# A change to a kernel

A Trainium2 kernel in Tile for eight cores. Each change is traced through the code before it is run; then its result is given, and at the end why.

## The inputs

From the reference program:

~~~python
D_MODEL = 1024
BATCH = 1
SEQ = 1024
DEPTH = 1
DEC_BATCH = 1
DEC_SEQ = 1024
PAST_LEN = 128
HEAD_DIM = 64
HEADS_PER_GROUP = 4
ATTN_PATTERNS = ((128, 1), (512, 4), (2048, 16))
N_ATTN_HEADS = HEADS_PER_GROUP * len(ATTN_PATTERNS)
ATTN_WIDTH = N_ATTN_HEADS * HEAD_DIM
ATTN_OUT_WIDTH = HEADS_PER_GROUP * HEAD_DIM
ROPE_DIM = HEAD_DIM // 4
ROPE_THETA = 500000.0
POOL_WINDOWS = (2, 4, 8, 16)
POOL_WIDTH = D_MODEL // 2
POOL_GROUP = POOL_WIDTH // len(POOL_WINDOWS)
IN_WIDTH = POOL_WIDTH + 3 * ATTN_WIDTH
D_FF = -(-8 * D_MODEL // (3 * 256)) * 256
BLOCK_Q = 64
NORM_EPS = 1e-6
kernel_name = "gated_pool_dilated_attn_encoder"
_drawn_inputs = setup_float32
def setup_float32(seed: int = 0) -> dict:
    key = jax.random.key(0)
    ks = jax.random.split(key, 18)
    f32 = jnp.float32
    def dense(k, shape, fan_in):
        return jax.random.normal(k, shape, f32) * (fan_in ** -0.5)
    def gain(k, shape):
        return 1.0 + 0.05 * jax.random.normal(k, shape, f32)
    return {
        "x_prompt": jax.random.normal(ks[0], (BATCH, SEQ, D_MODEL), f32),
        "x_sample": jax.random.normal(ks[1], (DEC_BATCH, DEC_SEQ, D_MODEL), f32),
        "norm_mix": gain(ks[2], (DEPTH, D_MODEL)),
        "w_in": dense(ks[3], (DEPTH, D_MODEL, IN_WIDTH), D_MODEL),
        "pool_maps": dense(ks[4], (DEPTH, len(POOL_WINDOWS), POOL_GROUP, POOL_GROUP), POOL_GROUP),
        "pool_scale": gain(ks[5], (DEPTH, POOL_WIDTH)),
        "w_up_pool": dense(ks[6], (DEPTH, POOL_WIDTH, D_MODEL), POOL_WIDTH),
        "w_up_attn": dense(ks[7], (DEPTH, ATTN_OUT_WIDTH, D_MODEL), ATTN_OUT_WIDTH),
        "w_gate": dense(ks[8], (DEPTH, D_MODEL, 2 * D_MODEL), D_MODEL),
        "b_gate": 0.02 * jax.random.normal(ks[9], (DEPTH, 2 * D_MODEL), f32),
        "w_out": dense(ks[10], (DEPTH, D_MODEL, D_MODEL), D_MODEL),
        "norm_ffn": gain(ks[11], (DEPTH, D_MODEL)),
        "w_ffn_gate": dense(ks[12], (DEPTH, D_MODEL, D_FF), D_MODEL),
        "w_ffn_up": dense(ks[13], (DEPTH, D_MODEL, D_FF), D_MODEL),
        "w_ffn_down": dense(ks[14], (DEPTH, D_FF, D_MODEL), D_FF),
        "norm_final": gain(ks[15], (D_MODEL,)),
    }
def setup_float32(seed=0):
    import zlib
    import numpy as np
    out = dict(_drawn_inputs(seed))
    spreads = {}
    factors = {'b_gate': 8.0}
    for name, (base, spread) in spreads.items():
        noise = np.random.default_rng([zlib.crc32(name.encode()), seed]).standard_normal(out[name].shape)
        drawn = base * np.exp(spread * noise) if base else spread * noise
        out[name] = __import__('jax').numpy.asarray(drawn.astype(out[name].dtype))
    for name, factor in factors.items():
        out[name] = (out[name] * factor).astype(out[name].dtype)
    return out
def setup_inputs():
    return {k: jnp.asarray(v).astype(jnp.bfloat16) for k, v in setup_float32(0).items()}
~~~

## The kernel

This version passes the check below.

~~~python
import numpy as np
import ml_dtypes
import concourse.bass as bass
from concourse import mybir
from concourse.kernels.custom_comms.mesh import (
    tile_mesh_allgather_device,
    tile_mesh_alltoall_device,
)
BF = mybir.dt.bfloat16
F32 = mybir.dt.float32
ACT = mybir.ActivationFunctionType
ALU = mybir.AluOpType
GROUPS = [list(range(8))]
EPS = 1e-6
NEG = -1e30
def input_shard_spec():
    return {}
def _tables():
    half = 8
    inv = (500000.0 ** (-np.arange(half, dtype=np.float32) / half)).astype(np.float32)
    ang = np.arange(1024, dtype=np.float32)[:, None] * inv[None, :]
    cos, sin = np.cos(ang).T, np.sin(ang).T
    c = np.ones((128, 1024), np.float32)
    s = np.zeros((128, 1024), np.float32)
    rot = np.zeros((128, 128), np.float32)
    for b in (0, 64):
        c[b : b + 8] = cos
        c[b + 8 : b + 16] = cos
        s[b : b + 8] = sin
        s[b + 8 : b + 16] = sin
        for e in range(8):
            rot[b + e + 8, b + e] = -1.0
            rot[b + e, b + e + 8] = 1.0
    q = np.arange(128)[:, None]
    k = np.arange(256)[None, :]
    mid = np.where((k >= q) & (k <= q + 128), 0.0, NEG)
    first = np.where(np.abs(k - q) <= 64, 0.0, NEG)
    last = np.where(np.abs(k - 128 - q) <= 64, 0.0, NEG)
    k2 = np.arange(128)[None, :]
    m2 = np.where((q % 2) == (k2 % 2), 0.0, NEG)
    ident = np.eye(128)
    pos = np.arange(1024)
    icnt = np.zeros((4, 1024), np.float32)
    for i, w in enumerate((2, 4, 8, 16)):
        lo = np.clip(pos - w // 2, 0, 1024)
        hi = np.clip(pos + w // 2, 0, 1024)
        icnt[i] = 1.0 / (hi - lo).astype(np.float32)
    bf = ml_dtypes.bfloat16
    return (
        ident.astype(bf),
        np.concatenate([rot, mid, first, last, m2], axis=1).astype(bf),
        np.concatenate([c, s], axis=1).astype(bf),
        icnt,
    )
def kernel(tc, ins, outs):
    nc = tc.nc
    pid = nc.partition_id()
    E = mybir.EngineType
    with tc.manual_schedule(engines={E.PE, E.SP, E.Activation, E.DVE}):
        _body(tc, nc, pid, ins, outs)
def _body(tc, nc, pid, ins, outs):
    hh = pid & 3
    seq = pid >> 2
    idn_np, pack_np, cs_np, icnt_np = _tables()
    idn_d = nc.inline_tensor(idn_np)
    pack_d = nc.inline_tensor(pack_np)
    cs_d = nc.inline_tensor(cs_np)
    icnt_d = nc.inline_tensor(icnt_np)
    w_in = ins["w_in"][0]
    xs_d = (ins["x_prompt"][0], ins["x_sample"][0])
    with (
        tc.sbuf_pool(name="const", bufs=1) as cp,
        tc.sbuf_pool(name="act", bufs=1) as ap,
        tc.sbuf_pool(name="work", bufs=2) as wp,
        tc.sbuf_pool(name="wring", bufs=1) as rp,
        tc.tile_pool(name="dram", bufs=1, space=bass.MemoryType.DRAM) as dp,
        tc.psum_pool(name="ps", bufs=1) as pp,
    ):
        def bank(tag, dt=F32, shape=(128, 512)):
            return pp.tile(list(shape), dt, name="ps" + tag, tag=tag, bufs=2)
        def wtile(nm):
            return rp.tile([128, 4096], BF, name=nm, tag="wring", bufs=7)
        e_ctx = tc.sbuf_pool(name="early", bufs=1)
        ep = e_ctx.__enter__()
        warm = cp.tile([128, 1], F32, name="warm")
        nc.vector.memset(warm[:], 0.0)
        nc.scalar.activation(warm[:], warm[:], ACT.Exp)
        x_seq = [ep.tile([128, 2, 1024], BF, name=f"x_seq{i}", tag=f"X{i}") for i in range(4)]
        is_a = seq < 1
        is_b = seq > 0
        def load_x(i):
            src = [x[256 * i : 256 * i + 256, :].rearrange("(t p) f -> p t f", p=128) for x in xs_d]
            nc.sync.dma_start(x_seq[i][:], src[0], cond=is_a, bounds_check="skip_entire_dma")
            nc.sync.dma_start(x_seq[i][:], src[1], cond=is_b, bounds_check="skip_entire_dma")
        wqkv = ep.tile([128, 8, 9, 64], BF, name="wqkv", tag="W")
        wq_src = w_in[:, 512:2816].rearrange(
            "(kt p) (t g hd e) -> p kt t g (hd e)", p=128, t=3, g=3, hd=4
        )
        col = hh * 64
        def wq_load(sl, t, g):
            nc.sync.dma_start(wqkv[:, :, sl, :], wq_src[:, :, t, g, bass.ds(col, 64)])
        load_x(0)
        idn = cp.tile([128, 128], BF, name="idn")
        nc.sync.dma_start(idn[:], idn_d[:, :])
        ident = idn[:, 0:128]
        vrow = cp.tile([32, 128], BF, name="vrow")
        nc.sync.dma_start(vrow[0:8, :], ins["norm_mix"][0].rearrange("(m p) -> m p", p=128))
        nc.sync.dma_start(vrow[8:16, :], ins["norm_ffn"][0].rearrange("(m p) -> m p", p=128))
        nc.sync.dma_start(vrow[16:32, :], ins["b_gate"][0].rearrange("(m p) -> m p", p=128))
        load_x(1)
        for g in range(3):
            wq_load(6 + g, 2, g)
        load_x(2)
        load_x(3)
        wq_load(2, 0, 2)
        wq_load(3, 1, 2)
        pack = cp.tile([128, 1024 + 0], BF, name="pack")
        nc.sync.dma_start(pack[:], pack_d[:, :])
        rotm = pack[:, 0:128]
        m_mid, m_first, m_last = (pack[:, 128 + 256 * i : 384 + 256 * i] for i in range(3))
        m2 = pack[:, 896:1024]
        cs = ep.tile([128, 2048], BF, name="cs")
        nc.sync.dma_start(cs[:], cs_d[:, :])
        wq_load(0, 0, 0)
        wq_load(1, 0, 1)
        wq_load(4, 1, 0)
        wq_load(5, 1, 1)
        wpool = ep.tile([128, 8, 128], BF, name="wpool")
        nc.sync.dma_start(
            wpool[:],
            w_in.rearrange("(kt p) c -> p kt c", p=128)[:, :, bass.ds(hh * 128, 128)],
        )
        xo = ap.tile([128, 2, 1024], BF, name="xo")
        for a in range(2):
            nc.sync.dma_start(xo[:, a, :], xs_d[a][bass.ds(pid * 128, 128), :])
        icnt = ep.tile([128, 1024], F32, name="icnt")
        nc.sync.dma_start(icnt[:], icnt_d[bass.ds(hh, 1), :].partition_broadcast(128))
        wg_src = ins["w_gate"][0].rearrange("(kt p) c -> p kt c", p=128)
        wg = []
        def load_wg(i):
            t = wtile("wg")
            nc.sync.dma_start(
                t[:].rearrange("p (kt c) -> p kt c", kt=8), wg_src[:, :, 512 * i : 512 * i + 512]
            )
            wg.append(t)
        load_wg(0)
        pmap = ep.tile([128, 128], BF, name="pmap")
        nc.sync.dma_start(
            pmap[:],
            ins["pool_maps"][0].rearrange("g c d -> (g c) d")[bass.ds(hh * 128, 128), :],
        )
        pscale = cp.tile([128, 1], BF, name="pscale")
        nc.sync.dma_start(
            pscale[:], ins["pool_scale"].rearrange("o (c u) -> (o c) u", u=1)[bass.ds(hh * 128, 128), :]
        )
        load_wg(1)
        load_wg(2)
        load_wg(3)
        wup = wtile("wup")
        nc.sync.dma_start(
            wup[:].rearrange("p (kt c) -> p kt c", kt=4),
            ins["w_up_pool"][0].rearrange("(kt p) c -> p kt c", p=128),
        )
        wua = ap.tile([128, 2, 1024], BF, name="wua")
        nc.sync.dma_start(wua[:], ins["w_up_attn"][0].rearrange("(kt p) c -> p kt c", p=128))
        wo_src = ins["w_out"][0].rearrange("(kt p) c -> p kt c", p=128)
        wo = []
        for i in range(2):
            t = wtile("wo")
            nc.sync.dma_start(
                t[:].rearrange("p (kt c) -> p kt c", kt=8), wo_src[:, :, 512 * i : 512 * i + 512]
            )
            wo.append(t)
        gfin = cp.tile([128, 1024], BF, name="gfin")
        nc.sync.dma_start(gfin[:], ins["norm_final"][:].unsqueeze(0).partition_broadcast(128))
        neghalf = cp.tile([128, 1], F32, name="neghalf")
        nc.gpsimd.memset(neghalf[:], -0.5)
        def rstd(ss_ap):
            v = wp.tile([128, 1], F32, name="rv", tag="rv", bufs=4)
            r = wp.tile([128, 1], F32, name="rr", tag="rr", bufs=4)
            nc.gpsimd.tensor_scalar(v[:], ss_ap, 1.0 / 1024, EPS, op0=ALU.mult, op1=ALU.add)
            nc.gpsimd.tensor_tensor(r[:], v[:], neghalf[:], op=ALU.pow)
            return r
        def sumsq(x_ap, dst):
            junk = wp.tile([128, 1024], BF, name="junk", tag="junk", bufs=2)
            nc.scalar.activation(junk[:, 0 : x_ap.shape[1]], x_ap, ACT.Square, accum_out=dst)
        def diag_of(r):
            d = wp.tile([128, 128], BF, name="diag", tag="diag", bufs=3)
            nc.vector.tensor_scalar(d[:], ident, r[:], None, op0=ALU.mult)
            return d
        def scaled_T(x_ap, d, gT, dst):
            for q in range(2):
                ps = bank("A", F32, (128, 4, 128))
                for kt in range(4):
                    c0 = 128 * (4 * q + kt)
                    nc.tensor.matmul(ps[:, kt, :], lhsT=x_ap[:, c0 : c0 + 128], rhs=d[:], start=True, stop=True)
                nc.vector.tensor_tensor(
                    dst[:, 4 * q : 4 * q + 4, :], ps[:],
                    gT[:, 4 * q : 4 * q + 4].unsqueeze(2).to_broadcast([128, 4, 128]), op=ALU.mult,
                )
        hT = ep.tile([128, 8, 1024], BF, name="hT")
        hO = ap.tile([128, 8, 256], BF, name="hO")
        vtok = ep.tile([128, 8, 3, 64], BF, name="vtok")
        vd = dp.tile([1024, 3, 64], BF, name="vd")
        ss_all = cp.tile([128, 12], F32, name="ss_all")
        gv = cp.tile([128, 32], F32, name="gv")
        gmT, gfT = gv[:, 0:8], gv[:, 8:16]
        bgh = gv[:, 16:32]
        q01 = ep.tile([128, 1024], BF, name="q01")
        k01 = ep.tile([128, 1024], BF, name="k01")
        q2 = ep.tile([64, 1024], BF, name="q2")
        k2 = ep.tile([64, 1024], BF, name="k2")
        def norm_start(i):
            src = x_seq[i // 2][:, i % 2, :] if i < 8 else xo[:, i - 8, :]
            sumsq(src, ss_all[:, i : i + 1])
            return src, diag_of(rstd(ss_all[:, i : i + 1]))
        def vproj(i):
            pv = bank("B")
            for kt in range(8):
                nc.tensor.matmul(
                    pv[:, 0:192], lhsT=hT[:, kt, i * 128 : i * 128 + 128], rhs=wqkv[:, kt, 6:9, :],
                    start=kt == 0, stop=kt == 7,
                )
            nc.scalar.copy(vtok[:, i], pv[:, 0:192].rearrange("p (g e) -> p g e", g=3))
        rope_pending = []
        def qk_mm(hf, c):
            s0 = (0, 4, 2)[c]
            sl = slice(512 * hf, 512 * hf + 512)
            ps = bank("M")
            for kt in range(8):
                nc.tensor.matmul(
                    ps[:], lhsT=wqkv[:, kt, s0 : s0 + 2, :].rearrange("p a e -> p (a e)"), rhs=hT[:, kt, sl],
                    start=kt == 0, stop=kt == 7,
                )
            qb = ep.tile([128, 512], BF, name="qb", tag="qb", bufs=2)
            nc.scalar.copy(qb[:], ps[:])
            rope_pending.append((hf, c, qb))
        def rope():
            hf, c, qb = rope_pending.pop(0)
            sl = slice(512 * hf, 512 * hf + 512)
            pr = bank("C")
            nc.tensor.matmul(pr[:], lhsT=rotm, rhs=qb[:], start=True, stop=True)
            t1 = ep.tile([128, 512], BF, name="t1", tag="t1", bufs=2)
            t2 = ep.tile([128, 512], BF, name="t2", tag="t2", bufs=2)
            nc.gpsimd.tensor_tensor(t1[:], qb[:], cs[:, sl], op=ALU.mult)
            nc.vector.tensor_tensor(t2[:], pr[:], cs[:, 1024 + 512 * hf : 1536 + 512 * hf], op=ALU.mult)
            if c == 2:
                nc.vector.tensor_tensor(q2[:, sl], t1[0:64], t2[0:64], op=ALU.add)
                nc.vector.tensor_tensor(k2[:, sl], t1[64:128], t2[64:128], op=ALU.add)
            else:
                nc.vector.tensor_tensor((q01, k01)[c][:, sl], t1[:], t2[:], op=ALU.add)
        vflat = vd[:].rearrange("n g e -> n (g e)")
        def vstore(hf):
            nc.gpsimd.dma_start(
                vflat[512 * hf : 512 * hf + 512, :].rearrange("(t p) c -> p t c", p=128),
                vtok[:, 4 * hf : 4 * hf + 4].rearrange("p t g e -> p t (g e)"),
            )
        st = norm_start(0)
        gps = bank("B", BF, (128, 1024))
        nc.tensor.transpose(gps[:, 0:32], vrow[:], ident[0:32, 0:32])
        nc.vector.tensor_copy(gv[:, 0:16], gps[:, 0:16])
        nc.vector.tensor_scalar(bgh, gps[:, 16:32], 0.5, None, op0=ALU.mult)
        after = {
            5: [lambda: qk_mm(0, 2)],
            6: [rope, lambda: qk_mm(0, 0)],
            7: [rope, lambda: qk_mm(0, 1)],
        }
        for i in range(8):
            src, d = st
            if i < 7:
                st = norm_start(i + 1)
            scaled_T(src, d, gmT, hT[:, :, i * 128 : i * 128 + 128])
            if i > 0:
                vproj(i - 1)
            if i == 4:
                vstore(0)
            for fn in after.get(i, ()):
                fn()
        st = norm_start(8)
        rope()
        vproj(7)
        vstore(1)
        v0 = ep.tile([128, 7, 64], BF, name="v0")
        nc.gpsimd.tensor_copy(v0[0:64], vtok[64:128, 0:7, 0, :])
        nc.gpsimd.tensor_copy(v0[64:128], vtok[0:64, 1:8, 0, :])
        v1 = ep.tile([128, 4, 2, 64], BF, name="v1")
        for b in range(2):
            nc.gpsimd.dma_start(
                v1[:, :, b, :], vd[512 * b : 512 * b + 512, 1, :].rearrange("(p r) e -> p r e", r=4)
            )
        v2 = ep.tile([128, 8, 64], BF, name="v2")
        nc.gpsimd.dma_start(v2[:], vd[:, 2, :].rearrange("(i c) e -> i c e", c=8))
        qk_mm(1, 2)
        src, d = st
        scaled_T(src, d, gmT, hO[:, :, 0:128])
        st = norm_start(9)
        rope()
        qk_mm(1, 0)
        src, d = st
        scaled_T(src, d, gmT, hO[:, :, 128:256])
        rope()
        qk_mm(1, 1)
        u = ep.tile([128, 1024], F32, name="u", tag="X1")
        ones = ep.tile([128, 512], BF, name="ones")
        nc.gpsimd.memset(ones[:], 1.0)
        cum = ep.tile([128, 1048], F32, name="cum", tag="X0")
        nc.gpsimd.memset(cum[:, 0:9], 0.0)
        pscale_f = cp.tile([128, 1], F32, name="pscale_f")
        nc.gpsimd.tensor_copy(pscale_f[:], pscale[:])
        def pool_mm(hf):
            ps = bank("M")
            for kt in range(8):
                nc.tensor.matmul(
                    ps[:], lhsT=wpool[:, kt, :], rhs=hT[:, kt, 512 * hf : 512 * hf + 512],
                    start=kt == 0, stop=kt == 7,
                )
            nc.scalar.copy(u[:, 512 * hf : 512 * hf + 512], ps[:])
        def pool_scan(hf):
            nc.vector.tensor_tensor_scan(
                cum[:, 9 + 512 * hf : 521 + 512 * hf], ones[:], u[:, 512 * hf : 512 * hf + 512],
                initial=0.0 if hf == 0 else cum[:, 520:521], op0=ALU.mult, op1=ALU.add,
            )
        pool_mm(0)
        rope()
        pool_mm(1)
        pool_scan(0)
        pool_scan(1)
        nc.gpsimd.tensor_copy(cum[:, 1033:1041], cum[:, 1032:1033].to_broadcast([128, 8]))
        w2 = nc.s_assert_within(
            ((hh & 1) + 1) * (((hh >> 1) * 3) + 1), 1, 8,
            skip_runtime_bounds_check_because="a power of two picked by two bits of the core index",
        )
        w2c = nc.s_assert_within(8 - w2, 0, 7, skip_runtime_bounds_check_because="w2 is 1 to 8")
        df = ep.tile([128, 1024], F32, name="df", tag="X2")
        pooled = ep.tile([128, 1024], BF, name="pooled")
        nc.gpsimd.tensor_tensor(
            df[:], cum[:, bass.ds(w2 + 8, 1024)], cum[:, bass.ds(w2c, 1024)], op=ALU.subtract
        )
        nc.gpsimd.tensor_tensor(df[:], df[:], icnt[:], op=ALU.mult)
        nc.gpsimd.tensor_tensor(pooled[:], df[:], u[:], op=ALU.subtract)
        mixp = ep.tile([128, 8, 128], BF, name="mixp")
        def pool_map(hf):
            ps = bank("M")
            nc.tensor.matmul(ps[:], lhsT=pmap[:], rhs=pooled[:, 512 * hf : 512 * hf + 512], start=True, stop=True)
            nc.scalar.activation(
                mixp[:, 4 * hf : 4 * hf + 4, :].rearrange("p t c -> p (t c)"), ps[:], ACT.Copy, scale=pscale_f[:]
            )
        th = ap.tile([128, 16, 256], BF, name="th")
        ga = ap.tile([128, 8, 256], BF, name="ga")
        pmx = ap.tile([128, 8, 128], BF, name="pmx")
        def gate(m):
            wv = wg[m // 4][:].rearrange("p (kt c) -> p kt c", kt=8)
            ps = bank("M")
            for kt in range(8):
                nc.tensor.matmul(
                    ps[:, 0:256], lhsT=wv[:, kt, 128 * (m % 4) : 128 * (m % 4) + 128], rhs=hO[:, kt, :],
                    start=kt == 0, stop=kt == 7,
                )
            nc.scalar.activation(th[:, m, :], ps[:, 0:256], ACT.Tanh, bias=bgh[:, m : m + 1], scale=0.5)
        def a_up(m):
            wupv = wup[:].rearrange("p (kt c) -> p kt c", kt=4)
            pmv = pmx[:].rearrange("p (a g) t -> p g a t", a=2)
            ps = bank("M")
            for kt in range(4):
                nc.tensor.matmul(
                    ps[:, 0:256], lhsT=wupv[:, kt, 128 * m : 128 * m + 128], rhs=pmv[:, kt],
                    start=kt == 0, stop=kt == 3,
                )
            nc.vector.scalar_tensor_tensor(
                ga[:, m, :], th[:, m, :], 1.0, ps[:, 0:256], op0=ALU.add, op1=ALU.mult
            )
        og = [ep.tile([128, 8, 66], F32, name=f"og{g}") for g in range(3)]
        jobs = []
        q2v = q2[:].rearrange("e (i c) -> e c i", c=8)
        k2v = k2[:].rearrange("e (i c) -> e c i", c=8)
        for c in range(8):
            jobs.append((2, c, q2v[:, c], k2v[:, c], m2, [v2[:, c, :]]))
        q1v = q01[64:128, :].rearrange("e (j r) -> e r j", r=4)
        k1v = k01[64:128, :].rearrange("e (j r) -> e r j", r=4)
        for r in range(4):
            for b in range(2):
                jobs.append(
                    (1, r * 2 + b, q1v[:, r, 128 * b : 128 * b + 128], k1v[:, r, :], (m_first, m_last)[b],
                     [v1[:, r, 0, :], v1[:, r, 1, :]])
                )
        for i in range(8):
            q_ap = q01[0:64, 128 * i : 128 * i + 128]
            if i == 0:
                jobs.append((0, i, q_ap, k01[0:64, 0:256], m_first, [vtok[:, 0, 0, :], vtok[:, 1, 0, :]]))
            elif i == 7:
                jobs.append((0, i, q_ap, k01[0:64, 768:1024], m_last, [vtok[:, 6, 0, :], vtok[:, 7, 0, :]]))
            else:
                jobs.append(
                    (0, i, q_ap, k01[0:64, 128 * i - 64 : 128 * i + 192], m_mid, [v0[:, i - 1, :], v0[:, i, :]])
                )
        pes, pTs = {}, {}
        po_now = [None]
        def at_S(j):
            g, t, q_ap, k_ap, mask, _ = jobs[j]
            n = mask.shape[1]
            ps = bank("B")
            nc.tensor.matmul(ps[:, 0:n], lhsT=q_ap, rhs=k_ap, start=True, stop=True)
            sm = ep.tile([128, 256], F32, name="sm", tag="sm", bufs=3)
            nm = og[g][:, t, 65:66]
            nc.vector.tensor_tensor_reduce(
                sm[:, 0:n], ps[:, 0:n], mask, scale=-0.125, scalar=1e38, op0=ALU.add, op1=ALU.min, accum_out=nm
            )
            pe = ep.tile([128, 256], BF, name="pe", tag="pe", bufs=3)
            nc.scalar.activation(
                pe[:, 0:n], sm[:, 0:n], ACT.Exp, bias=nm, scale=-1.0, accum_out=og[g][:, t, 64:65]
            )
            pes[j] = pe
        def at_T(j):
            n = len(jobs[j][5])
            pe = pes.pop(j)
            tp = bank("A", BF, (128, 8, 128))
            for i in range(n):
                nc.tensor.transpose(tp[:, i, :], pe[:, 128 * i : 128 * i + 128], ident)
            pT = ep.tile([128, 2, 128], BF, name="pT", tag="pT", bufs=3)
            nc.vector.tensor_copy(pT[:, 0:n, :], tp[:, 0:n, :])
            pTs[j] = pT
        def at_AV(j):
            g, t, _, _, _, vs = jobs[j]
            pT = pTs.pop(j)
            if j % 4 == 0:
                po_now[0] = bank("C", F32, (128, 4, 64))
            po = po_now[0]
            for i, v in enumerate(vs):
                nc.tensor.matmul(po[:, j % 4, :], lhsT=pT[:, i, :], rhs=v, start=i == 0, stop=i == len(vs) - 1)
            if j % 4 == 3:
                nc.scalar.copy(og[g][:, t - 3 : t + 1, 0:64], po[:])
        scr = [None, dp.tile([1024, 66], F32, name="scr1"), dp.tile([1024, 66], F32, name="scr2")]
        tg = [og[0], ep.tile([128, 8, 66], F32, name="t1g"), ep.tile([128, 8, 66], F32, name="t2g")]
        def to_tokens(g):
            if g == 2:
                nc.gpsimd.dma_start(scr[2][:].rearrange("(i c) e -> i c e", c=8), og[2][:])
            else:
                s1v = scr[1][:].rearrange("(b p r) e -> p r b e", b=2, r=4)
                o1v = og[1][:].rearrange("p (r b) e -> p r b e", b=2)
                for b in range(2):
                    nc.gpsimd.dma_start(s1v[:, :, b, :], o1v[:, :, b, :])
            nc.gpsimd.dma_start(tg[g][:], scr[g][:].rearrange("(t p) e -> p t e", p=128))
        m12 = ep.tile([128, 8, 66], F32, name="m12")
        def combine(eng, xs, out_nm, out_den, out_o, n, last):
            nc.vector.tensor_tensor(out_nm, xs[0][2], xs[1][2], op=ALU.min)
            w = wp.tile([128, 2, 8], F32, name="cw", tag="cw", bufs=2)
            for i in range(2):
                eng.tensor_tensor(w[:, i, 0:n], out_nm, xs[i][2], op=ALU.subtract)
            nc.scalar.activation(w[:, :, 0:n], w[:, :, 0:n], ACT.Exp)
            dd = wp.tile([128, 2, 8], F32, name="cd", tag="cd", bufs=2)
            for i in range(2):
                eng.tensor_tensor(dd[:, i, 0:n], w[:, i, 0:n], xs[i][1], op=ALU.mult)
            eng.tensor_tensor(out_den, dd[:, 0, 0:n], dd[:, 1, 0:n], op=ALU.add)
            if last:
                nc.vector.reciprocal(out_den, out_den)
                for i in range(2):
                    eng.tensor_tensor(w[:, i, 0:n], w[:, i, 0:n], out_den, op=ALU.mult)
            big = ep.tile([128, 2, 8, 64], F32, name="big", tag="big", bufs=2)
            for i in range(2):
                eng.tensor_tensor(
                    big[:, i, 0:n], xs[i][0], w[:, i, 0:n].unsqueeze(2).to_broadcast([128, n, 64]), op=ALU.mult
                )
            eng.tensor_tensor(out_o, big[:, 0, 0:n], big[:, 1, 0:n], op=ALU.add)
        def parts_of(t, lo, hi):
            return (t[:, lo:hi, 0:64], t[:, lo:hi, 64], t[:, lo:hi, 65])
        mrg = ep.tile([128, 8, 64], BF, name="mrg")
        fin = ep.tile([128, 2, 8], F32, name="fin")
        def pre_merge():
            combine(
                nc.gpsimd, [parts_of(tg[1], 0, 8), parts_of(tg[2], 0, 8)],
                m12[:, :, 65], m12[:, :, 64], m12[:, :, 0:64], 8, False,
            )
        def merge(hf):
            lo, hi = 4 * hf, 4 * hf + 4
            combine(
                nc.vector, [parts_of(tg[0], lo, hi), parts_of(m12, lo, hi)],
                fin[:, 0, lo:hi], fin[:, 1, lo:hi], mrg[:, lo:hi, :], 4, True,
            )
        gates = list(range(16))
        NJ = len(jobs)
        fill = {}
        for j in range(NJ + 3):
            if j < NJ:
                at_S(j)
            if 0 <= j - 2 < NJ:
                at_T(j - 2)
            if 0 <= j - 3 < NJ:
                at_AV(j - 3)
            if j == 10:
                to_tokens(2)
            if j == 18:
                to_tokens(1)
            if j == 3:
                pool_map(0)
            elif j == 4:
                pool_map(1)
                tile_mesh_alltoall_device(tc, pmx[:], mixp[:], replica_groups=GROUPS)
            elif j % 3 != 2 and len(gates) > 2:
                gate(gates.pop(0))
            if j == NJ:
                pre_merge()
        merge(0)
        merge(1)
        mrv = ap.tile([128, 8, 64], BF, name="mrv")
        tile_mesh_alltoall_device(tc, mrv[:], mrg[:], replica_groups=GROUPS)
        e_ctx.__exit__(None, None, None)
        l_ctx = tc.sbuf_pool(name="late", bufs=1, reuse_waits="tile")
        lp = l_ctx.__enter__()
        fg_src = ins["w_ffn_gate"][0].rearrange("(kt p) c -> p kt c", p=128)
        fu_src = ins["w_ffn_up"][0].rearrange("(kt p) c -> p kt c", p=128)
        fgu = []
        for j in range(11):
            t = wtile("fgu")
            tv = t[:].rearrange("p (u kt c) -> p u kt c", u=2, kt=8)
            nc.sync.dma_start(tv[:, 0], fg_src[:, :, 256 * j : 256 * j + 256])
            nc.sync.dma_start(tv[:, 1], fu_src[:, :, 256 * j : 256 * j + 256])
            fgu.append(tv)
        fd_src = ins["w_ffn_down"][0].rearrange("(ft p) c -> p ft c", p=128)
        fd = []
        for j in range(6):
            n = 4 if j < 5 else 2
            t = lp.tile([128, n, 1024], BF, name=f"fd{j}")
            nc.sync.dma_start(t[:], fd_src[:, 4 * j : 4 * j + n, :])
            fd.append(t)
        for m in gates:
            gate(m)
        for m in range(8):
            a_up(m)
        mT = ap.tile([128, 2, 256], BF, name="mT")
        tp = bank("A", BF, (128, 8, 128))
        for a in range(2):
            for kt in range(2):
                nc.tensor.transpose(
                    tp[:, kt * 2 + a, :],
                    mrv[:, 4 * a + 2 * kt : 4 * a + 2 * kt + 2, :].rearrange("p s e -> p (s e)"),
                    ident,
                )
        nc.vector.tensor_copy(mT[:].rearrange("p k t -> p (k t)"), tp[:, 0:4, :].rearrange("p a t -> p (a t)"))
        mixT = lp.tile([128, 8, 256], BF, name="mixT")
        for m in range(8):
            ps = bank("MC"[m % 2])
            for kt in range(2):
                nc.tensor.matmul(
                    ps[:, 0:256], lhsT=wua[:, kt, 128 * m : 128 * m + 128], rhs=mT[:, kt, :],
                    start=kt == 0, stop=kt == 1,
                )
            gb = wp.tile([128, 256], BF, name="gb", tag="gb", bufs=3)
            nc.vector.scalar_tensor_tensor(
                gb[:], th[:, 8 + m, :], 1.0, ps[:, 0:256], op0=ALU.add, op1=ALU.mult
            )
            nc.vector.tensor_tensor(mixT[:, m, :], gb[:], ga[:, m, :], op=ALU.add)
        x2 = lp.tile([128, 2, 1024], F32, name="x2")
        x2b = lp.tile([128, 2, 1024], BF, name="x2b")
        h2T = lp.tile([128, 8, 256], BF, name="h2T")
        sf = cp.tile([128, 2, 3], F32, name="sf")
        dg = []
        for a in range(2):
            for hf in range(2):
                ps = bank("MC"[hf])
                wv = wo[hf][:].rearrange("p (kt c) -> p kt c", kt=8)
                for kt in range(8):
                    nc.tensor.matmul(
                        ps[:], lhsT=mixT[:, kt, 128 * a : 128 * a + 128], rhs=wv[:, kt, :],
                        start=kt == 0, stop=kt == 7,
                    )
                sl = slice(512 * hf, 512 * hf + 512)
                nc.vector.scalar_tensor_tensor(
                    x2[:, a, sl], ps[:], 0.5, xo[:, a, sl], op0=ALU.mult, op1=ALU.add
                )
                nc.gpsimd.tensor_copy(x2b[:, a, sl], x2[:, a, sl])
                sumsq(x2[:, a, sl], sf[:, a, hf : hf + 1])
            nc.vector.tensor_tensor(sf[:, a, 2:3], sf[:, a, 0:1], sf[:, a, 1:2], op=ALU.add)
            dg.append(diag_of(rstd(sf[:, a, 2:3])))
        actT = lp.tile([128, 22, 256], BF, name="actT")
        def ffn_block(f, t0, t1):
            n = t1 - t0
            tv = fgu[f // 2]
            cl = slice(128 * (f % 2), 128 * (f % 2) + 128)
            pg = bank("MC"[f % 2])
            for w in range(2):
                for kt in range(8):
                    nc.tensor.matmul(
                        pg[:, 256 * w : 256 * w + n], lhsT=tv[:, w, kt, cl], rhs=h2T[:, kt, t0:t1],
                        start=kt == 0, stop=kt == 7,
                    )
            sg = wp.tile([128, 256], BF, name="sg", tag="sg", bufs=3)
            nc.scalar.activation(sg[:, 0:n], pg[:, 0:n], ACT.Silu)
            nc.vector.tensor_tensor(actT[:, f, t0:t1], pg[:, 256 : 256 + n], sg[:, 0:n], op=ALU.mult)
        scaled_T(x2b[:, 0, :], dg[0], gfT, h2T[:, :, 0:128])
        for f in range(3):
            ffn_block(f, 0, 128)
        scaled_T(x2b[:, 1, :], dg[1], gfT, h2T[:, :, 128:256])
        for f in range(3):
            ffn_block(f, 128, 256)
        for f in range(3, 22):
            ffn_block(f, 0, 256)
        for a in range(2):
            x3 = lp.tile([128, 1024], F32, name="x3", tag="x3", bufs=1)
            xg = lp.tile([128, 1024], F32, name="xg", tag="xg", bufs=1)
            y = wp.tile([128, 1024], BF, name="y", tag="y", bufs=2)
            s3 = wp.tile([128, 3], F32, name="s3", tag="s3", bufs=2)
            for hf in range(2):
                ps = bank("MC"[hf])
                for f in range(22):
                    nc.tensor.matmul(
                        ps[:], lhsT=actT[:, f, 128 * a : 128 * a + 128],
                        rhs=fd[f // 4][:, f % 4, 512 * hf : 512 * hf + 512],
                        start=f == 0, stop=f == 21,
                    )
                sl = slice(512 * hf, 512 * hf + 512)
                nc.vector.tensor_tensor(x3[:, sl], ps[:], x2[:, a, sl], op=ALU.add)
                sumsq(x3[:, sl], s3[:, hf : hf + 1])
                nc.gpsimd.tensor_tensor(xg[:, sl], x3[:, sl], gfin[:, sl], op=ALU.mult)
            nc.vector.tensor_tensor(s3[:, 2:3], s3[:, 0:1], s3[:, 1:2], op=ALU.add)
            r = rstd(s3[:, 2:3])
            nc.scalar.activation(y[:, 0:512], xg[:, 0:512], ACT.Copy, scale=r[:])
            nc.vector.tensor_scalar(y[:, 512:1024], xg[:, 512:1024], r[:], None, op0=ALU.mult)
            for hf in range(2):
                sl = slice(512 * hf, 512 * hf + 512)
                every = wtile("every")
                ev = every[:].rearrange("p (r f) -> p r f", r=8)
                tile_mesh_allgather_device(tc, ev, y[:, sl], "R p f -> S p R f", replica_groups=GROUPS)
                nc.sync.dma_start(
                    outs[a][0].rearrange("(r p) f -> p r f", p=128)[:, :, sl], ev,
                    cond=pid < 1, bounds_check="skip_entire_dma",
                )
        l_ctx.__exit__(None, None, None)
~~~

## The check

Each version is built for the chip and then run in the instruction-level simulator with its race detector on. The run must end, and the outputs must be finite and agree with the reference within bounds. A version can fail by a data race, a semaphore race, a deadlock, NaN or inf, wrong values, a read of memory that it has not written, or a refusal by the build. The simulator fills memory that was never written with NaN and refuses most reads of bytes that still belong to an earlier tile. Tile gives a tile its slot at its first write; tiles of one tag take their slots in the order in which the code first writes them, while other ready work may be reordered; a deadlock over slots is found when the kernel is built.

## Change 1, to the kernel above

~~~diff
--- before.py
+++ after.py
@@ -84,66 +84,54 @@
         ep = e_ctx.__enter__()
         warm = cp.tile([128, 1], F32, name="warm")
         nc.vector.memset(warm[:], 0.0)
-        nc.scalar.activation(warm[:], warm[:], ACT.Exp)
         x_seq = [ep.tile([128, 2, 1024], BF, name=f"x_seq{i}", tag=f"X{i}") for i in range(4)]
-        is_a = seq < 1
-        is_b = seq > 0
-        def load_x(i):
-            src = [x[256 * i : 256 * i + 256, :].rearrange("(t p) f -> p t f", p=128) for x in xs_d]
-            nc.sync.dma_start(x_seq[i][:], src[0], cond=is_a, bounds_check="skip_entire_dma")
-            nc.sync.dma_start(x_seq[i][:], src[1], cond=is_b, bounds_check="skip_entire_dma")
+        def load_x(x):
+            for i in range(4):
+                nc.sync.dma_start(x_seq[i][:], x[256 * i : 256 * i + 256, :].rearrange("(t p) f -> p t f", p=128))
+        with tc.If(seq < 1) as arm:
+            load_x(xs_d[0])
+        with arm.Else():
+            load_x(xs_d[1])
         wqkv = ep.tile([128, 8, 9, 64], BF, name="wqkv", tag="W")
         wq_src = w_in[:, 512:2816].rearrange(
             "(kt p) (t g hd e) -> p kt t g (hd e)", p=128, t=3, g=3, hd=4
         )
         col = hh * 64
-        def wq_load(sl, t, g):
-            nc.sync.dma_start(wqkv[:, :, sl, :], wq_src[:, :, t, g, bass.ds(col, 64)])
-        load_x(0)
+        def wq_load(eng, sl, t, g):
+            eng.dma_start(wqkv[:, :, sl, :], wq_src[:, :, t, g, bass.ds(col, 64)])
         idn = cp.tile([128, 128], BF, name="idn")
-        nc.sync.dma_start(idn[:], idn_d[:, :])
+        nc.scalar.dma_start(idn[:], idn_d[:, :])
         ident = idn[:, 0:128]
         vrow = cp.tile([32, 128], BF, name="vrow")
-        nc.sync.dma_start(vrow[0:8, :], ins["norm_mix"][0].rearrange("(m p) -> m p", p=128))
-        nc.sync.dma_start(vrow[8:16, :], ins["norm_ffn"][0].rearrange("(m p) -> m p", p=128))
-        nc.sync.dma_start(vrow[16:32, :], ins["b_gate"][0].rearrange("(m p) -> m p", p=128))
-        load_x(1)
+        nc.scalar.dma_start(vrow[0:8, :], ins["norm_mix"][0].rearrange("(m p) -> m p", p=128))
         for g in range(3):
-            wq_load(6 + g, 2, g)
-        load_x(2)
-        load_x(3)
-        wq_load(2, 0, 2)
-        wq_load(3, 1, 2)
-        pack = cp.tile([128, 1024 + 0], BF, name="pack")
+            wq_load(nc.scalar, 6 + g, 2, g)
+        nc.scalar.dma_start(vrow[8:16, :], ins["norm_ffn"][0].rearrange("(m p) -> m p", p=128))
+        nc.scalar.dma_start(vrow[16:32, :], ins["b_gate"][0].rearrange("(m p) -> m p", p=128))
+        nc.scalar.activation(warm[:], warm[:], ACT.Exp)
+        wq_load(nc.sync, 2, 0, 2)
+        wq_load(nc.sync, 3, 1, 2)
+        pack = cp.tile([128, 1024], BF, name="pack")
         nc.sync.dma_start(pack[:], pack_d[:, :])
         rotm = pack[:, 0:128]
         m_mid, m_first, m_last = (pack[:, 128 + 256 * i : 384 + 256 * i] for i in range(3))
         m2 = pack[:, 896:1024]
         cs = ep.tile([128, 2048], BF, name="cs")
         nc.sync.dma_start(cs[:], cs_d[:, :])
-        wq_load(0, 0, 0)
-        wq_load(1, 0, 1)
-        wq_load(4, 1, 0)
-        wq_load(5, 1, 1)
+        wq_load(nc.sync, 0, 0, 0)
+        wq_load(nc.sync, 1, 0, 1)
+        wq_load(nc.sync, 4, 1, 0)
+        wq_load(nc.sync, 5, 1, 1)
+        xo = ap.tile([128, 2, 1024], BF, name="xo")
+        for a in range(2):
+            nc.sync.dma_start(xo[:, a, :], xs_d[a][bass.ds(pid * 128, 128), :])
         wpool = ep.tile([128, 8, 128], BF, name="wpool")
         nc.sync.dma_start(
             wpool[:],
             w_in.rearrange("(kt p) c -> p kt c", p=128)[:, :, bass.ds(hh * 128, 128)],
         )
-        xo = ap.tile([128, 2, 1024], BF, name="xo")
-        for a in range(2):
-            nc.sync.dma_start(xo[:, a, :], xs_d[a][bass.ds(pid * 128, 128), :])
         icnt = ep.tile([128, 1024], F32, name="icnt")
         nc.sync.dma_start(icnt[:], icnt_d[bass.ds(hh, 1), :].partition_broadcast(128))
-        wg_src = ins["w_gate"][0].rearrange("(kt p) c -> p kt c", p=128)
-        wg = []
-        def load_wg(i):
-            t = wtile("wg")
-            nc.sync.dma_start(
-                t[:].rearrange("p (kt c) -> p kt c", kt=8), wg_src[:, :, 512 * i : 512 * i + 512]
-            )
-            wg.append(t)
-        load_wg(0)
         pmap = ep.tile([128, 128], BF, name="pmap")
         nc.sync.dma_start(
             pmap[:],
@@ -153,26 +141,25 @@
         nc.sync.dma_start(
             pscale[:], ins["pool_scale"].rearrange("o (c u) -> (o c) u", u=1)[bass.ds(hh * 128, 128), :]
         )
-        load_wg(1)
-        load_wg(2)
-        load_wg(3)
-        wup = wtile("wup")
-        nc.sync.dma_start(
-            wup[:].rearrange("p (kt c) -> p kt c", kt=4),
-            ins["w_up_pool"][0].rearrange("(kt p) c -> p kt c", p=128),
-        )
-        wua = ap.tile([128, 2, 1024], BF, name="wua")
-        nc.sync.dma_start(wua[:], ins["w_up_attn"][0].rearrange("(kt p) c -> p kt c", p=128))
+        wg_src = ins["w_gate"][0].rearrange("(kt p) c -> p kt c", p=128)
+        wg, wo = [], []
+        def load_wg(i):
+            t = wtile("wg")
+            nc.sync.dma_start(
+                t[:].rearrange("p (kt c) -> p kt c", kt=8), wg_src[:, :, 512 * i : 512 * i + 512]
+            )
+            wg.append(t)
         wo_src = ins["w_out"][0].rearrange("(kt p) c -> p kt c", p=128)
-        wo = []
-        for i in range(2):
+        def load_wo(i):
             t = wtile("wo")
             nc.sync.dma_start(
                 t[:].rearrange("p (kt c) -> p kt c", kt=8), wo_src[:, :, 512 * i : 512 * i + 512]
             )
             wo.append(t)
+        wua = ap.tile([128, 2, 1024], BF, name="wua")
         gfin = cp.tile([128, 1024], BF, name="gfin")
-        nc.sync.dma_start(gfin[:], ins["norm_final"][:].unsqueeze(0).partition_broadcast(128))
+        load_wg(0)
+        load_wg(1)
         neghalf = cp.tile([128, 1], F32, name="neghalf")
         nc.gpsimd.memset(neghalf[:], -0.5)
         def rstd(ss_ap):
@@ -242,7 +229,7 @@
             nc.tensor.matmul(pr[:], lhsT=rotm, rhs=qb[:], start=True, stop=True)
             t1 = ep.tile([128, 512], BF, name="t1", tag="t1", bufs=2)
             t2 = ep.tile([128, 512], BF, name="t2", tag="t2", bufs=2)
-            nc.gpsimd.tensor_tensor(t1[:], qb[:], cs[:, sl], op=ALU.mult)
+            nc.vector.tensor_tensor(t1[:], qb[:], cs[:, sl], op=ALU.mult)
             nc.vector.tensor_tensor(t2[:], pr[:], cs[:, 1024 + 512 * hf : 1536 + 512 * hf], op=ALU.mult)
             if c == 2:
                 nc.vector.tensor_tensor(q2[:, sl], t1[0:64], t2[0:64], op=ALU.add)
@@ -251,11 +238,13 @@
                 nc.vector.tensor_tensor((q01, k01)[c][:, sl], t1[:], t2[:], op=ALU.add)
         vflat = vd[:].rearrange("n g e -> n (g e)")
         def vstore(hf):
-            nc.gpsimd.dma_start(
+            nc.sync.dma_start(
                 vflat[512 * hf : 512 * hf + 512, :].rearrange("(t p) c -> p t c", p=128),
                 vtok[:, 4 * hf : 4 * hf + 4].rearrange("p t g e -> p t (g e)"),
             )
-        st = norm_start(0)
+        ones = ep.tile([128, 512], BF, name="ones")
+        nc.gpsimd.memset(ones[:], 1.0)
+        st = [norm_start(0), norm_start(1)]
         gps = bank("B", BF, (128, 1024))
         nc.tensor.transpose(gps[:, 0:32], vrow[:], ident[0:32, 0:32])
         nc.vector.tensor_copy(gv[:, 0:16], gps[:, 0:16])
@@ -266,45 +255,46 @@
             7: [rope, lambda: qk_mm(0, 1)],
         }
         for i in range(8):
-            src, d = st
-            if i < 7:
-                st = norm_start(i + 1)
+            src, d = st.pop(0)
             scaled_T(src, d, gmT, hT[:, :, i * 128 : i * 128 + 128])
+            st.append(norm_start(i + 2))
             if i > 0:
                 vproj(i - 1)
             if i == 4:
                 vstore(0)
+                load_wg(2)
             for fn in after.get(i, ()):
                 fn()
-        st = norm_start(8)
-        rope()
         vproj(7)
         vstore(1)
         v0 = ep.tile([128, 7, 64], BF, name="v0")
         nc.gpsimd.tensor_copy(v0[0:64], vtok[64:128, 0:7, 0, :])
         nc.gpsimd.tensor_copy(v0[64:128], vtok[0:64, 1:8, 0, :])
+        v2 = ep.tile([128, 8, 64], BF, name="v2")
+        nc.sync.dma_start(v2[:], vd[:, 2, :].rearrange("(i c) e -> i c e", c=8))
         v1 = ep.tile([128, 4, 2, 64], BF, name="v1")
         for b in range(2):
-            nc.gpsimd.dma_start(
+            nc.sync.dma_start(
                 v1[:, :, b, :], vd[512 * b : 512 * b + 512, 1, :].rearrange("(p r) e -> p r e", r=4)
             )
-        v2 = ep.tile([128, 8, 64], BF, name="v2")
-        nc.gpsimd.dma_start(v2[:], vd[:, 2, :].rearrange("(i c) e -> i c e", c=8))
+        load_wg(3)
+        wup = wtile("wup")
+        nc.sync.dma_start(
+            wup[:].rearrange("p (kt c) -> p kt c", kt=4),
+            ins["w_up_pool"][0].rearrange("(kt p) c -> p kt c", p=128),
+        )
         qk_mm(1, 2)
-        src, d = st
+        rope()
+        src, d = st.pop(0)
         scaled_T(src, d, gmT, hO[:, :, 0:128])
-        st = norm_start(9)
+        qk_mm(1, 0)
         rope()
-        qk_mm(1, 0)
-        src, d = st
+        src, d = st.pop(0)
         scaled_T(src, d, gmT, hO[:, :, 128:256])
-        rope()
         qk_mm(1, 1)
         u = ep.tile([128, 1024], F32, name="u", tag="X1")
-        ones = ep.tile([128, 512], BF, name="ones")
-        nc.gpsimd.memset(ones[:], 1.0)
         cum = ep.tile([128, 1048], F32, name="cum", tag="X0")
-        nc.gpsimd.memset(cum[:, 0:9], 0.0)
+        nc.vector.memset(cum[:, 0:9], 0.0)
         pscale_f = cp.tile([128, 1], F32, name="pscale_f")
         nc.gpsimd.tensor_copy(pscale_f[:], pscale[:])
         def pool_mm(hf):
@@ -325,7 +315,7 @@
         pool_mm(1)
         pool_scan(0)
         pool_scan(1)
-        nc.gpsimd.tensor_copy(cum[:, 1033:1041], cum[:, 1032:1033].to_broadcast([128, 8]))
+        nc.vector.tensor_copy(cum[:, 1033:1041], cum[:, 1032:1033].to_broadcast([128, 8]))
         w2 = nc.s_assert_within(
             ((hh & 1) + 1) * (((hh >> 1) * 3) + 1), 1, 8,
             skip_runtime_bounds_check_because="a power of two picked by two bits of the core index",
@@ -333,11 +323,11 @@
         w2c = nc.s_assert_within(8 - w2, 0, 7, skip_runtime_bounds_check_because="w2 is 1 to 8")
         df = ep.tile([128, 1024], F32, name="df", tag="X2")
         pooled = ep.tile([128, 1024], BF, name="pooled")
-        nc.gpsimd.tensor_tensor(
+        nc.vector.tensor_tensor(
             df[:], cum[:, bass.ds(w2 + 8, 1024)], cum[:, bass.ds(w2c, 1024)], op=ALU.subtract
         )
-        nc.gpsimd.tensor_tensor(df[:], df[:], icnt[:], op=ALU.mult)
-        nc.gpsimd.tensor_tensor(pooled[:], df[:], u[:], op=ALU.subtract)
+        nc.vector.tensor_tensor(df[:], df[:], icnt[:], op=ALU.mult)
+        nc.vector.tensor_tensor(pooled[:], df[:], u[:], op=ALU.subtract)
         mixp = ep.tile([128, 8, 128], BF, name="mixp")
         def pool_map(hf):
             ps = bank("M")
@@ -433,13 +423,13 @@
         tg = [og[0], ep.tile([128, 8, 66], F32, name="t1g"), ep.tile([128, 8, 66], F32, name="t2g")]
         def to_tokens(g):
             if g == 2:
-                nc.gpsimd.dma_start(scr[2][:].rearrange("(i c) e -> i c e", c=8), og[2][:])
+                nc.sync.dma_start(scr[2][:].rearrange("(i c) e -> i c e", c=8), og[2][:])
             else:
                 s1v = scr[1][:].rearrange("(b p r) e -> p r b e", b=2, r=4)
                 o1v = og[1][:].rearrange("p (r b) e -> p r b e", b=2)
                 for b in range(2):
-                    nc.gpsimd.dma_start(s1v[:, :, b, :], o1v[:, :, b, :])
-            nc.gpsimd.dma_start(tg[g][:], scr[g][:].rearrange("(t p) e -> p t e", p=128))
+                    nc.sync.dma_start(s1v[:, :, b, :], o1v[:, :, b, :])
+            nc.sync.dma_start(tg[g][:], scr[g][:].rearrange("(t p) e -> p t e", p=128))
         m12 = ep.tile([128, 8, 66], F32, name="m12")
         def combine(eng, xs, out_nm, out_den, out_o, n, last):
             nc.vector.tensor_tensor(out_nm, xs[0][2], xs[1][2], op=ALU.min)
@@ -487,12 +477,16 @@
             if 0 <= j - 3 < NJ:
                 at_AV(j - 3)
             if j == 10:
+                nc.sync.dma_start(wua[:], ins["w_up_attn"][0].rearrange("(kt p) c -> p kt c", p=128))
                 to_tokens(2)
+                load_wo(0)
             if j == 18:
                 to_tokens(1)
-            if j == 3:
+                load_wo(1)
+                nc.sync.dma_start(gfin[:], ins["norm_final"][:].unsqueeze(0).partition_broadcast(128))
+            if j == 7:
                 pool_map(0)
-            elif j == 4:
+            elif j == 8:
                 pool_map(1)
                 tile_mesh_alltoall_device(tc, pmx[:], mixp[:], replica_groups=GROUPS)
             elif j % 3 != 2 and len(gates) > 2:
@@ -509,7 +503,7 @@
         fg_src = ins["w_ffn_gate"][0].rearrange("(kt p) c -> p kt c", p=128)
         fu_src = ins["w_ffn_up"][0].rearrange("(kt p) c -> p kt c", p=128)
         fgu = []
-        for j in range(11):
+        def load_fgu(j):
             t = wtile("fgu")
             tv = t[:].rearrange("p (u kt c) -> p u kt c", u=2, kt=8)
             nc.sync.dma_start(tv[:, 0], fg_src[:, :, 256 * j : 256 * j + 256])
@@ -517,11 +511,8 @@
             fgu.append(tv)
         fd_src = ins["w_ffn_down"][0].rearrange("(ft p) c -> p ft c", p=128)
         fd = []
-        for j in range(6):
-            n = 4 if j < 5 else 2
-            t = lp.tile([128, n, 1024], BF, name=f"fd{j}")
-            nc.sync.dma_start(t[:], fd_src[:, 4 * j : 4 * j + n, :])
-            fd.append(t)
+        load_fgu(0)
+        load_fgu(1)
         for m in gates:
             gate(m)
         for m in range(8):
@@ -536,6 +527,13 @@
                     ident,
                 )
         nc.vector.tensor_copy(mT[:].rearrange("p k t -> p (k t)"), tp[:, 0:4, :].rearrange("p a t -> p (a t)"))
+        for j in range(2, 11):
+            load_fgu(j)
+        for j in range(6):
+            n = 4 if j < 5 else 2
+            t = lp.tile([128, n, 1024], BF, name=f"fd{j}")
+            nc.sync.dma_start(t[:], fd_src[:, 4 * j : 4 * j + n, :])
+            fd.append(t)
         mixT = lp.tile([128, 8, 256], BF, name="mixT")
         for m in range(8):
             ps = bank("MC"[m % 2])
@@ -554,23 +552,37 @@
         h2T = lp.tile([128, 8, 256], BF, name="h2T")
         sf = cp.tile([128, 2, 3], F32, name="sf")
         dg = []
-        for a in range(2):
-            for hf in range(2):
-                ps = bank("MC"[hf])
-                wv = wo[hf][:].rearrange("p (kt c) -> p kt c", kt=8)
-                for kt in range(8):
-                    nc.tensor.matmul(
-                        ps[:], lhsT=mixT[:, kt, 128 * a : 128 * a + 128], rhs=wv[:, kt, :],
-                        start=kt == 0, stop=kt == 7,
-                    )
-                sl = slice(512 * hf, 512 * hf + 512)
+        def w_out(a, hf, kts, ps):
+            wv = wo[hf][:].rearrange("p (kt c) -> p kt c", kt=8)
+            for kt in kts:
+                nc.tensor.matmul(
+                    ps[:], lhsT=mixT[:, kt, 128 * a : 128 * a + 128], rhs=wv[:, kt, :],
+                    start=kt == 0, stop=kt == 7,
+                )
+        def resid(a, hf, ps):
+            sl = slice(512 * hf, 512 * hf + 512)
+            for dst in (x2b, x2):
                 nc.vector.scalar_tensor_tensor(
-                    x2[:, a, sl], ps[:], 0.5, xo[:, a, sl], op0=ALU.mult, op1=ALU.add
-                )
-                nc.gpsimd.tensor_copy(x2b[:, a, sl], x2[:, a, sl])
-                sumsq(x2[:, a, sl], sf[:, a, hf : hf + 1])
-            nc.vector.tensor_tensor(sf[:, a, 2:3], sf[:, a, 0:1], sf[:, a, 1:2], op=ALU.add)
+                    dst[:, a, sl], ps[:], 0.5, xo[:, a, sl], op0=ALU.mult, op1=ALU.add
+                )
+            sumsq(x2b[:, a, sl], sf[:, a, hf : hf + 1])
+        def norm2(a):
+            nc.gpsimd.tensor_tensor(sf[:, a, 2:3], sf[:, a, 0:1], sf[:, a, 1:2], op=ALU.add)
             dg.append(diag_of(rstd(sf[:, a, 2:3])))
+        for hf in range(2):
+            ps = bank("MC"[hf])
+            w_out(0, hf, range(8), ps)
+            resid(0, hf, ps)
+        norm2(0)
+        ps = bank("M")
+        w_out(1, 0, range(8), ps)
+        resid(1, 0, ps)
+        ps = bank("C")
+        w_out(1, 1, range(4), ps)
+        scaled_T(x2b[:, 0, :], dg[0], gfT, h2T[:, :, 0:128])
+        w_out(1, 1, range(4, 8), ps)
+        resid(1, 1, ps)
+        norm2(1)
         actT = lp.tile([128, 22, 256], BF, name="actT")
         def ffn_block(f, t0, t1):
             n = t1 - t0
@@ -586,13 +598,13 @@
             sg = wp.tile([128, 256], BF, name="sg", tag="sg", bufs=3)
             nc.scalar.activation(sg[:, 0:n], pg[:, 0:n], ACT.Silu)
             nc.vector.tensor_tensor(actT[:, f, t0:t1], pg[:, 256 : 256 + n], sg[:, 0:n], op=ALU.mult)
-        scaled_T(x2b[:, 0, :], dg[0], gfT, h2T[:, :, 0:128])
-        for f in range(3):
+        for f in range(4):
+            if f == 3:
+                scaled_T(x2b[:, 1, :], dg[1], gfT, h2T[:, :, 128:256])
             ffn_block(f, 0, 128)
-        scaled_T(x2b[:, 1, :], dg[1], gfT, h2T[:, :, 128:256])
-        for f in range(3):
+        for f in range(4):
             ffn_block(f, 128, 256)
-        for f in range(3, 22):
+        for f in range(4, 22):
             ffn_block(f, 0, 256)
         for a in range(2):
             x3 = lp.tile([128, 1024], F32, name="x3", tag="x3", bufs=1)
~~~

### Trace

1. The diff, in order.
 - x loads: the conditional DMA pairs become `tc.If(seq < 1)` / `arm.Else()`, writing `x_seq` (tags X0 to X3).
 - Weights and constants: `idn`, `vrow` and the three v slices of `wqkv` move to the scalar queue; `wq_load` takes an engine; the warm Exp moves below them.
 - `xo`, `wpool`, `icnt`, `pmap` are reordered. The `wring` loads of wg, wup, wo are spread out; `wua` and `gfin` are written later.
 - `rope`: `t1` moves to vector. `vstore`, `v1`, `v2`, `to_tokens` move to sync. `ones` is set earlier.
 - Norm pipeline: `st` becomes a list two deep (tag diag, bufs=3).
 - After the eighth token tile, the `rope()` and `qk_mm` order changes (tags qb, M, C; tensors q01, k01, q2, k2).
 - Pooling moves to vector; `pool_map` moves to j 7 and 8.
 - `fgu` and `fd` loads move; `w_out`, `resid`, `norm2` are split out; the first FFN blocks become four.

2. The If arms. Each core takes one arm, and both arms write all four `x_seq[i]` in full with `[128, 2, 1024]` from 256 rows. Loop i = 0 covers rows 0 to 255, i = 3 rows 768 to 1023. No byte of `x_seq` is left out on either arm. How the builder places a tile first written inside an arm is not printed.

3. Slices of `wqkv`. Are all nine written? Scalar writes 6, 7, 8; sync writes 2, 3, then 0, 1, 4, 5. That is all of 0 to 8. `vrow` rows 0:8, 8:16 and 16:32 are written before the transpose that reads all 32. The warm tile is memset before its Exp.

4. Norm pipeline. Initially `st = [norm_start(0), norm_start(1)]`. At i=0 entry 0 is popped, used, and `norm_start(2)` appended. At i=4 entry 4 goes and 6 joins. At i=7 entry 7 goes and 9 joins, leaving 8 and 9. Index 9 selects `xo[:, 1, :]` and `ss_all[:, 9:10]`, inside 12 columns. At most two diags wait and one is being allocated after the popped one's last reader was issued, so three buffers suffice. The two later `st.pop(0)` take 8 and 9.

5. The rope queue. `qk_mm` appends to `rope_pending`; `rope` does `rope_pending.pop(0)`. Does every append get a pop? In the loop, i=5 appends (0,2); i=6 pops it and appends (0,0); i=7 pops that and appends (0,1). The old code then had a `rope()` directly after the loop; the diff removes it with `norm_start(8)`.
 New sequence: `qk_mm(1, 2)`, then `rope()` pops (0,1). `qk_mm(1, 0)`, then `rope()` pops (1,2). The `rope()` that stood after the second `scaled_T` is removed too. `qk_mm(1, 1)` leaves (1,0) and (1,1). The unchanged lines `pool_mm(0)`, `rope()`, `pool_mm(1)` pop (1,0).
 Six appends, five pops: 2 in the loop, 2 after it, 1 in the pooling. The old tail had 4 pops (after the loop, after `norm_start(9)`, after the second `scaled_T`, in pooling); the new one has 3. No later line calls `rope`. Entry (hf=1, c=1) stays in the list.

6. What (1,1) was to write. With c=1, `rope` runs `nc.vector.tensor_tensor((q01, k01)[c][:, sl], ...)` with sl = 512:1024, so k01 columns 512 to 1023 on all 128 partitions. Is there another writer? The only other k01 write is (0,1), columns 0:512. The tile `k01` has its own name in `early` with bufs=1, no memset, no DMA. Those bytes are never written in this kernel.

7. Who reads them. Jobs 0 to 7 use q2 and k2, which are whole: (0,2) and (1,2) were popped. Job 8 is g=1, r=0, b=0: `k1v[:, r, :]` is `k01[64:128, :]` viewed with r=4, that is columns 0, 4, ..., 1020, so 128 of its 256 columns lie in 512:1024. `at_S(8)` at j=8 gives it as `rhs=k_ap` to the matmul. All eight g=1 jobs do the same. In g=0, job i=4 reads 448:704, and i=7 reads 768:1024. The masks add -1e30 to a score, which does not remove a NaN. The read is on every core and every schedule.

8. Ring of seven. First writes: wg0, wg1, wg2, wg3, wup, wo0, wo1, exactly 7 slots, then fgu0 and fgu1 over wg0 and wg1. Are those free? Gate trips: 27 values of j, 18 with j%3 != 2; j=7 goes to `pool_map(0)` (j=8 is already excluded), leaving 17, enough for 14 gates, so wg0 and wg1 are done. fgu2 takes wg2; fgu3 and fgu4 wait on gates 14, 15 and `a_up`, issued earlier; fgu5 and fgu6 wait on `w_out`, which needs no later SP load; fgu7 waits on `ffn_block` 0 and 1, which need no fd. No cycle.

9. Qb slots. With bufs=2, pending reaches (0,1),(1,2), then (1,2),(1,0), then (1,0),(1,1). Each third allocation follows the pop and reads of the slot it takes. The undrained entry blocks nothing, so the missing pop makes no deadlock.

10. Tail. `ps` of C for `w_out(1, 1)` is held across `scaled_T`, which uses tag A; kt 0 to 3 then 4 to 7 stay one group in its own bank, with start only at kt=0. `resid` writes x2b then x2, both full halves, and `sumsq` reads x2b after it. `norm2` on GpSimd touches only SBUF. `ffn_block` 0 to 3 on 0:128 and on 128:256, then 4 to 21 whole, covers all of actT; `dg[1]` exists before f=3.

11. Late loads. `wua` is written at j=10 and read after the loop; `gfin` at j=18 and read at the end; `wo` by j=18. The to_tokens(2) call at j=10 follows `at_AV(7)` in the same trip. `vd` store and reload share a tile whose dependence is tracked; the order rests on that, not on the sync queue, since the Trainium skill says two DMAs through one engine are not ordered.

12. Weighing. Only the rope count fails: k01[:, 512:1024] is consumed at job 8 without ever being written, certain on every schedule. NaN in the scores would be its consequence. The forecast is a read of unwritten memory, met first as that read and not as a later output check.

Verdict before the run: it reads memory that it has not written, or goes out of bounds (chance of passing: 3 in 100).

### Result

The version read memory that it had not written, or went out of bounds.

~~~text
concourse.bass_interp.WorkerFailure: Worker process crashed during simulation: 1 (exit code 1), 2 (exit code 1), 3 (exit code 1), 4 (exit code 1), 5 (exit code 1), 6 (exit code 1), 7 (exit code 1), 8 (exit code 1)
Worker 1 raised RuntimeError: Attempt to read data for sbuf tensor k01_199 (id: 32) accessed memory that's partially uninitialized
(The other workers' errors are in this exception's `raised`, and on stderr.)
~~~

## Trying a fix

Step 5 of the trace found this fault: worker 1's `k01_199` is `k01`, whose columns 512 to 1023 await the unpopped (1,1). A repair owes a sixth `rope()`; restoring the removed one directly after the loop keeps pending entries shortest and lets the pooling call pop (1,1).

~~~diff
--- before.py
+++ after.py
@@ -266,4 +266,5 @@
             for fn in after.get(i, ()):
                 fn()
+        rope()
         vproj(7)
         vstore(1)
~~~

The restored call pops (0,1); the next two pop (1,2) and (1,0), and the pooling call pops (1,1). Six appends then meet six pops, and both halves of `k01` are written before job 8. At most one entry waits, within the two `qb` buffers, and no tag is added. The remaining risk is a fault that the first read hid, in the moved loads, the arms or the tail, where the recount finds no cycle or unwritten byte. Chance of passing: 90 in 100.

The patched version passed the check.

The pass confirms that the sixth pop closes the fault and that no second one lay behind it in the simulator; the patched version was not run on a chip. The patch cures the fault. It gives up the change's lag: after the loop each `rope()` pops the entry that the `qk_mm` just before it appended. A `rope()` after `pool_mm(1)` would also drain (1,1) before the jobs and keep that lag.

## Why change 1 failed

The deciding rule is the check's refusal of a read of unwritten bytes. It comes from the simulator, applied to a pop count in the code. Before the change the fourth `rope()` of the tail, the one between the two `pool_mm` calls, took the last entry, so the k tile was whole before any attention job read it. A chip would be harmed too (not run): by the code, the scores would use whatever SBUF held there.

The trace in hindsight. The forecast was right, by the real cause. Step 5 decided it, and steps 6 and 7 turned the leftover entry into the unwritten half and its readers; all three hold on recount. The patched version's pass settles, for the simulator only, the doubts closed in steps 4, 8 and 10 on diags, ring slots and the tail. It does not test step 9's case of two waiting entries, since with the restored call at most one waits. Step 2 left open the placement of a tile first written inside an `If` arm, and step 11 leaned on unprinted dependence tracking for `vd`; the patched version keeps both and passes.

To carry over. When a change reorders calls that feed and drain a Python list while the kernel is traced, count appends against pops over the whole program and name the tensor slice that each undrained entry would have written.
